# A change to a kernel

A Trainium2 kernel in Tile for eight cores. Each change is traced through the code before it is run; then its result is given, and at the end why.

## The inputs

From the reference program:

~~~python
D_MODEL = 1024
BATCH = 1
SEQ = 2048
DEPTH = 1
CTX_LEN = 256
GRID_W = 64
CHUNK = 128
ROWS_PER_CHUNK = CHUNK // GRID_W
GM_HEADS = 8
GM_HEAD_DIM = 128
GM_WIDTH = GM_HEADS * GM_HEAD_DIM
SSD_HEADS = 16
SSD_HEAD_DIM = 64
SSD_WIDTH = SSD_HEADS * SSD_HEAD_DIM
SSD_STATE = 128
SSD_GROUPS = 2
SSD_HPG = SSD_HEADS // SSD_GROUPS
SSD_CONV = 5
SSD_CHUNK = 128
CONV_CH = SSD_WIDTH + 2 * SSD_GROUPS * SSD_STATE
SSD_IN_WIDTH = SSD_WIDTH + CONV_CH + 2 * SSD_HEADS
MIX_WIDTH = GM_WIDTH + SSD_WIDTH
IN_WIDTH = 2 * GM_WIDTH + SSD_IN_WIDTH
FFN_HIDDEN = -(-8 * D_MODEL // (3 * 256)) * 256
N_MOD = 6
EPS = 1e-6
kernel_name = "hybrid_gmlp_ssd_dit_block"
_first_inputs = setup_float32
_narrow_inputs = setup_float32
~~~

The reference program's inputs, by name, type and shape, before any split over the cores:

~~~text
x: bfloat16 [1, 2048, 1024]
c: bfloat16 [1, 1024]
ctx: bfloat16 [1, 256, 1024]
c_ctx: bfloat16 [1024]
w_ada: bfloat16 [1, 1024, 6144]
b_ada: bfloat16 [1, 6144]
norm1_w: bfloat16 [1, 1024]
w_in: bfloat16 [1, 1024, 4640]
gm_norm_w: bfloat16 [1, 1024]
gm_ws: bfloat16 [1, 8, 128, 128]
gm_bs: bfloat16 [1, 8, 128]
conv_w: bfloat16 [1, 5, 1536]
conv_b: bfloat16 [1, 1536]
ssd_A_log: bfloat16 [1, 2, 16]
ssd_dt_bias: bfloat16 [1, 2, 16]
ssd_D: bfloat16 [1, 16]
ssd_norm_w: bfloat16 [1, 1024]
w_out: bfloat16 [1, 2048, 1024]
norm2_w: bfloat16 [1, 1024]
ffn_w13: bfloat16 [1, 1024, 5632]
ffn_w2: bfloat16 [1, 2816, 1024]
final_norm_w: bfloat16 [1024]
~~~

## The kernel

This version passes the check below. Parts that the changes do not touch are left out, as marked.

~~~python
import concourse.bass as bass
import concourse.tile as tile
from concourse import mybir
from concourse.libnrt import PhysicalAddress, get_dma_mask_from_physical, logical_to_physical_core_id
from concourse.kernels.custom_comms.mesh import tile_mesh_allgather_device, tile_mesh_alltoall_device
F32 = mybir.dt.float32
BF = mybir.dt.bfloat16
I32 = mybir.dt.int32
AF = mybir.ActivationFunctionType
ALU = mybir.AluOpType
AX = mybir.AxisListType
RG = [list(range(8))]
EPS = 1e-6
ds = bass.ds
def input_shard_spec():
    return {}
def kernel(tc, ins, outs):
    nc = tc.nc
    V, S, T, P = nc.vector, nc.scalar, nc.tensor, nc.gpsimd
    out = outs[0]
    x = ins["x"][:, :, :].rearrange("b t d -> (b t) d")
    ctx = ins["ctx"][:, :, :].rearrange("b t d -> (b t) d")
# ... lines 23 to 27 left out
    PEB = (1, 3, 5, 8, 9, 10, 11)
    pid = nc.sync.partition_id()
    pidv = nc.vector.partition_id()
    from contextlib import ExitStack
    with ExitStack() as st, nc.allow_non_contiguous_dma(reason="param slices"):
        const = st.enter_context(tc.tile_pool(name="const", bufs=1))
        wp = st.enter_context(tc.tile_pool(name="wp", bufs=7))
        qp = st.enter_context(tc.tile_pool(name="qp", bufs=1))
        small = st.enter_context(tc.tile_pool(name="small", bufs=2))
        psum = st.enter_context(tc.tile_pool(name="psum", bufs=1, space=bass.MemoryType.PSUM))
        def mm():
            return psum.tile([128, 512], F32, tag="mm", name="mm", bufs=2)
        def pj():
            return psum.tile([128, 512], F32, tag="pj", name="pj", bufs=2)
        def trp(shape, dt=BF, tag="tr"):
            return psum.tile(shape, dt, tag=tag, name="trp", bufs=2 if tag == "op" else 1)
        def yps():
            return psum.tile([128, 512], F32, tag="y", name="yps", bufs=1)
        def ops():
            return psum.tile([128, 512], F32, tag="op", name="ops", bufs=2)
        ssd = st.enter_context(tc.tile_pool(name="ssd", bufs=1))
        def q4(shape, dt, name):
            return qp.tile(shape, dt, tag="q4", name=name, bufs=8)
        def q2(shape, dt, name):
            return qp.tile(shape, dt, tag="q2", name=name, bufs=11)
        def w8(shape, name):
            return wp.tile(shape, BF, tag="w8", name=name)
        def after(later, earlier, sync=False):
            tc.add_manual_dep(later.ins, earlier.ins.name,
                              mybir.DependencyInfo(mybir.DependencyClass.Sync if sync else mybir.DependencyClass.NoSync,
                                                   mybir.DependencyReason.DATA), reason="order")
        def load(dst, src, dep=None, eng=None):
            i = (eng or nc.sync).dma_start(out=dst, in_=src)
            if dep is not None:
                after(i, dep, True)
            return i
        def wload(src, kind, dep=None):
            t = w8([128, 8, 512], kind)
            load(t[:], src, dep=dep)
            return t
        junk = const.tile([1, 4], F32, name="junk")
        def arrived(ap):
            return P.tensor_copy(out=junk[:, 0:1], in_=ap)
        def rows(eng, t, r0, name, n):
            a = ins[name]
            nd = len(a.shape)
            a = a[tuple(slice(None) for _ in range(nd))]
            if nd == 3:
                a = a.rearrange("a b c -> (a b c)")
            elif nd == 2:
                a = a.rearrange("a b -> (a b)")
            eng.dma_start(out=t[r0:r0 + n, :], in_=a.rearrange("(r c) -> r c", c=128))
        def feat_t(xns, kk, tag):
            tp = trp([128, 4, 256], tag=tag)
            for i in range(2):
                for k in range(4):
                    T.transpose(tp[:, k, i * 128:(i + 1) * 128], xns[i][:, (kk * 4 + k) * 128:(kk * 4 + k + 1) * 128], ident[:])
            return tp
        def feat_e(tp, kk, v, dst, off):
            for k in range(4):
                q = kk * 4 + k
                if kk:
                    S.activation(out=dst[:, q, off:off + 256], in_=tp[:, k], func=AF.Identity, scale=scs[:, v, q:q + 1], bias=shs[:, v, q:q + 1])
                else:
                    V.tensor_scalar(out=dst[:, q, off:off + 256], in0=tp[:, k], scalar1=scs[:, v, q:q + 1], scalar2=shs[:, v, q:q + 1], op0=ALU.mult, op1=ALU.add)
        last_r = [None]
        def rstd_of(ms, p=128, order=None):
            w = ms.shape[1]
            r = small.tile([128, 16], F32, tag="rr", name="rr", bufs=3)
            i = S.activation(out=r[0:p, 0:w], in_=ms, func=AF.Ln, bias=epsb[0:p])
            if order is not None:
                after(i, order)
            last_r[0] = S.activation(out=r[0:p, 0:w], in_=r[0:p, 0:w], func=AF.Exp, scale=-0.5)
            return r[0:p, 0:w]
        def rstd_v(ms, fill=()):
            w = ms.shape[1]
            fill = iter(fill)
            t = small.tile([128, 4, 16], F32, tag="rp", name="rp", bufs=3)
# ... lines 106 to 112 left out
            for _ in range(2):
                if w == 1:
                    V.tensor_scalar(out=b, in0=y, scalar1=y, scalar2=xe, op0=ALU.mult, op1=ALU.mult)
                else:
                    V.tensor_tensor(out=a, in0=y, in1=y, op=ALU.mult)
                    next(fill, None)
# ... lines 119 to 125 left out
        def sumsq(src, dst, p=128):
            sq = small.tile([128, 1024], BF, tag="sqj", name="sqj", bufs=1)
            S.activation(out=sq[0:p], in_=src, func=AF.Square, scale=1.0 / 32, accum_out=dst)
        def rms_tok(src):
            ssq = small.tile([128, 1], F32, tag="ssq", name="ssq", bufs=2)
            sumsq(src, ssq[:])
            r = rstd_v(ssq[:])
            xn = small.tile([128, 1024], BF, tag="xn", name="xn", bufs=3)
            V.tensor_scalar(out=xn[:], in0=src, scalar1=r, scalar2=None, op0=ALU.mult)
            return xn
        def conv_tap0(src, w, b):
            acc = small.tile([128, 256], F32, tag="cacc", name="cacc", bufs=3)
            S.activation(out=acc[:], in_=src[:, 0:256], func=AF.Identity, scale=w[:, 0], bias=b)
            return acc
        def conv_taps(acc, src, w):
            for j in range(1, 5):
                V.scalar_tensor_tensor(out=acc[:], in0=src[:, j:j + 256], scalar=w[:, j], in1=acc[:], op0=ALU.mult, op1=ALU.add)
        with tc.manual_schedule():
            S.preload_act_table_set("natural_log_exp_and_others")
            PB = const.tile([128, 128], BF, name="PB")
            PA = const.tile([128, 128], BF, name="PA")
# ... lines 147 to 151 left out
            ones = const.tile([128, 128], BF, name="ones")
            identf = small.tile([128, 128], F32, tag="xn", name="identf", bufs=3)
# ... lines 154 to 156 left out
            ident = const.tile([128, 128], BF, name="ident")
            V.tensor_copy(out=ident[:], in_=identf[:])
            epsb = const.tile([128, 1], F32, name="epsb")
            V.memset(epsb[:], EPS)
            hm = const.tile([128, 8, 4], F32, name="hm")
# ... lines 162 to 164 left out
            wa1 = w8([128, 8, 256], "wa1")
            load(wa1[:], ins["w_ada"][:, :, :].rearrange("o (k p) n -> p (o k) n", p=128)[:, :, ds(pid * 256, 256)])
            xt = []
            for i in range(2):
                t = q2([128, 1024], BF, f"x{i}")
                load(t[:], x[ds(pid * 256 + i * 128, 128), :])
                xt.append(t)
            ba = const.tile([2, 6, 128], BF, name="ba")
            b_ada3 = ins["b_ada"][:, :].rearrange("o (m r c) -> o m r c", m=6, r=8)
            for v in range(2):
                load(ba[v:v + 1, 0:2, :].rearrange("o m c -> o (m c)"), ins["b_ada"][:, ds(pid * 256, 256)])
            load(ba[0:1, 2:6], b_ada3[:, 2:6, ds(pid, 1), :].rearrange("o m r c -> o m (r c)"))
            xh = small.tile([4, 1024], BF, tag="xn", name="xh", bufs=3)
            x3 = x.rearrange("(c t) d -> c t d", c=8)
            load(xh[0:2], x3[ds((pid + 7) % 8, 1), 254:256, :].rearrange("c t d -> (c t) d"))
            load(xh[2:4], x3[ds((pid + 1) % 8, 1), 0:2, :].rearrange("c t d -> (c t) d"))
            wdt = const.tile([128, 8, 32], BF, name="wdt")
            load(wdt[:], w_in[:, :, 4608:4640])
            wx0 = w8([128, 8, 512], "wxx")
            load(wx0[:, :, 0:256], w_in[:, :, 3072:3328])
            bcs = const.tile([128, 80], BF, name="bcs")
# ... lines 186 to 191 left out
            for op, pat, cm in ((ALU.is_ge, 1, -1), (ALU.is_ge, -1, 1), (ALU.is_gt, -1, 1), (ALU.is_gt, 1, -1)):
                m = const.tile([128, 128], BF, name=f"mask{len(masks)}")
# ... lines 194 to 198 left out
            sil = const.tile([128, 2, 8], BF, name="sil")
            den = const.tile([128, 16], F32, name="den")
            V.tensor_scalar(out=den[:], in0=pbt_ps[:, 0:16], scalar1=-80.0, scalar2=None, op0=ALU.max)
            S.activation(out=den[:], in_=den[:], func=AF.Exp, scale=-1.0)
            V.tensor_scalar(out=den[:], in0=den[:], scalar1=1.0, scalar2=None, op0=ALU.add)
            V.reciprocal(out=den[:], in_=den[:])
# ... lines 205 to 207 left out
            PAT = const.tile([128, 80], F32, name="PAT")
# ... lines 209 to 211 left out
            Ab = const.tile([128, 32], F32, name="Ab")
            S.activation(out=Ab[:], in_=bcs[:, 32:64], func=AF.Exp)
            a1 = mm()
            for k in range(8):
                T.matmul(a1[0:2, 0:256], lhsT=sil[:, :, k], rhs=wa1[:, k, :], start=(k == 0), stop=(k == 7))
            a1s = const.tile([2, 256], BF, name="a1s")
# ... lines 218 to 223 left out
            for i in range(2):
                t = q2([128, 1024], BF, f"ct{i}")
                load(t[:], ctx[i * 128:(i + 1) * 128, :])
                ct.append(t)
# ... lines 228 to 235 left out
            ssx = small.tile([128, 2], F32, tag="ssx", name="ssx", bufs=1)
# ... lines 237 to 239 left out
            ssh = small.tile([128, 1], F32, tag="ssq", name="ssh", bufs=2)
# ... lines 241 to 243 left out
            for i in range(2):
                xn = small.tile([128, 1024], BF, tag="xn", name="xn", bufs=3)
                V.tensor_scalar(out=xn[:], in0=xt[i][:], scalar1=rx[:, i:i + 1], scalar2=None, op0=ALU.mult)
                xns.append(xn)
            V.tensor_scalar(out=xh[:], in0=xh[:], scalar1=rh, scalar2=None, op0=ALU.mult)
            mE = []
            for mk in (le, ge):
                t = const.tile([128, 128, 8], BF, name=f"mE{len(mE)}")
                mE.append(t)
            hT = q4([128, 8, 260], BF, "hT")
            m1p = psum.tile([128, 32], BF, tag="mm", name="m1p", bufs=2)
# ... lines 255 to 258 left out
            shs = const.tile([128, 2, 8], F32, name="shs")
            scs = const.tile([128, 2, 8], F32, name="scs")
# ... lines 261 to 264 left out
            hp = psum.tile([128, 8, 4], BF, tag="mm", name="hp", bufs=2)
# ... lines 266 to 269 left out
            ht1 = small.tile([128, 8, 4], F32, tag="ht1", name="ht1", bufs=1)
            hmd = const.tile([128, 1, 4], F32, name="hmd")
# ... lines 272 to 279 left out
            wcx = w8([128, 8, 256], "wcx")
            load(wcx[:, :, 0:128], w_in[:, :, ds(pid * 128 + 3072, 128)])
            load(wcx[:, :, 128:256], w_in[:, :, ds((pid // 4) * 128 + 4096, 128)])
            wa2 = w8([128, 8, 4, 128], "wa2")
            for m in range(4):
                load(wa2[:, :, m], w_ada[:, :, 2 + m, ds(pid, 1), :].rearrange("p k r c -> p k (r c)"))
            wz = [wload(w_in[:, :, 2048 + n * 512:2560 + n * 512], "wz") for n in range(2)]
            wsn = q2([128, 8, 128], BF, "wsn")
            load(wsn[:], ins["gm_ws"][:, :, :, :].rearrange("o h t s -> t (o h) s"))
            bsb = q2([128, 8, 128], BF, "bsb")
            load(bsb[:].rearrange("p h t -> p (h t)"), ins["gm_bs"][:, :, :].rearrange("o h t -> o (h t)").broadcast_to([128, 1024]))
            ssdwb = q2([128, 1024], BF, "ssdwb")
            load(ssdwb[:], ins["ssd_norm_w"][:, :].broadcast_to([128, 1024]))
            def dt_proj(lhs, ps=mm):
                dp = ps()
                for i in range(2):
                    for k in range(8):
                        T.matmul(dp[:, i * 32:(i + 1) * 32], lhsT=lhs(k, i), rhs=wdt[:, k, :], start=(k == 0), stop=(k == 7))
                return dp
            def dt_soft(dp, nm, order=None):
                raw = small.tile([128, 2, 32], F32, tag="raw", name="raw", bufs=1)
                V.tensor_tensor(out=raw[:], in0=dp[:, 0:64].rearrange("p (c h) -> p c h", c=2), in1=bcs[:, None, 0:32].broadcast_to([128, 2, 32]), op=ALU.add)
                na = small.tile([128, 2, 32], F32, tag="na", name="na", bufs=1)
                V.scalar_tensor_tensor(out=na[:], in0=raw[:], scalar=-1.0, in1=raw[:], op0=ALU.mult, op1=ALU.min)
                i = S.activation(out=na[:], in_=na[:], func=AF.Exp)
                if order is not None:
                    after(i, order)
                S.activation(out=na[:], in_=na[:], func=AF.Ln, bias=1.0)
                dt = ssd.tile([128, 2, 32], F32, name=f"dt_{nm}")
                V.scalar_tensor_tensor(out=dt[:], in0=raw[:], scalar=0.0, in1=na[:], op0=ALU.max, op1=ALU.add)
                a = ssd.tile([128, 2, 32], F32, name=f"a_{nm}")
                V.scalar_tensor_tensor(out=a[:], in0=dt[:], scalar=-1.0, in1=Ab[:, None, :].broadcast_to([128, 2, 32]), op0=ALU.mult, op1=ALU.mult)
                ah = ssd.tile([128, 2, 32], BF, name=f"ah_{nm}")
                V.tensor_copy(out=ah[:], in_=a[:])
                al = ssd.tile([128, 2, 32], BF, name=f"al_{nm}")
                V.tensor_tensor(out=al[:], in0=a[:], in1=ah[:], op=ALU.subtract)
                return dt, ah, al
            def dt_decays(dt, ah, al, nm, ps=mm):
                de = ps()
                def acc(col, n, terms):
                    tot = 2 * len(terms)
                    q = 0
                    for (m, c, h0) in terms:
                        for src in (ah, al):
                            T.matmul(de[:, col:col + n], lhsT=m[:], rhs=src[:, c, h0:h0 + n], start=(q == 0), stop=(q == tot - 1))
                            q += 1
                acc(0, 16, [(gt, 0, 0), (ones, 1, 0)])
# ... lines 327 to 340 left out
                dec = ssd.tile([128, n], F32, name=f"dec_{nm}")
                i = S.activation(out=dec[:], in_=de[:, 0:n], func=AF.Exp)
                wc = ssd.tile([128, 2, 32], BF, name=f"wc_{nm}")
                V.tensor_tensor(out=wc[:], in0=dt[:], in1=dec[:, 0:64].rearrange("p (c h) -> p c h", c=2), op=ALU.mult)
                return dec, wc, i
            xbcT = ssd.tile([128, 12, 256], BF, name="xbcT")
            xtok = q4([128, 2, 64, 16], BF, "xtok")
            Btok = ssd.tile([128, 2, 2, 128], BF, name="Btok")
# ... lines 349 to 351 left out
            def gated(i):
                if gate[0] is not None:
                    after(i, gate[0])
                return i
            def weighted(c, wcol, g, name, eng=V):
                xw = ssd.tile([128, 64, 8], BF, tag="xw", name=name, bufs=16)
                i = eng.tensor_tensor(out=xw[:], in0=xtok[:, c, :, g * 8:(g + 1) * 8], in1=wcol[:, None, g * 8:(g + 1) * 8].broadcast_to([128, 64, 8]), op=ALU.mult)
                gated(i)
                return xw
            def weigh(g):
                return [[weighted(c, wc[:, c, d * 16:(d + 1) * 16], g, "xw") for c in range(2)] for d in range(2)]
            def state(g):
                for d in range(2):
                    sp = ops()
                    for c in range(2):
                        T.matmul(sp[:], lhsT=Btok[:, c, g], rhs=xws[g][d][c][:], start=(c == 0), stop=(c == 1))
                    o = sndb[:, 4 * g:4 * g + 4, d * 128:(d + 1) * 128].rearrange("p o (h e) -> p h o e", h=2)
                    i = sp[:].rearrange("p (e o h) -> p h o e", o=4, h=2)
                    for h in range(2):
                        if d == 0:
                            S.copy(out=o[:, h], in_=i[:, h])
                        else:
                            gate[0] = V.tensor_copy(out=o[:, h], in_=i[:, h])
            state_of = {}
            def c_proj(n, b):
                p = (mm, pj)[n % 2]()
                for k in range(8):
                    T.matmul(p[:, 0:260], lhsT=wxx[b // 4][:, k, (b % 4) * 128:(b % 4 + 1) * 128] if b < 8 else wbc[:, k, (b - 8) * 128:(b - 7) * 128], rhs=hT[:, k, :], start=(k == 0), stop=(k == 7))
                state_of[b] = p
                if b in PEB:
                    raw = small.tile([128, 260], BF, tag="craw", name="craw", bufs=2)
                    S.copy(out=raw[:], in_=p[:, 0:260])
                    state_of[b] = raw
                else:
                    acc = conv_tap0(p, convw[:, :, b:b + 1], convb[:, b:b + 1])
                    conv_taps(acc, p, convw[:, :, b:b + 1])
                    state_of[b] = acc
            def c_taps(b):
                if b in PEB:
                    p2 = ops()
                    for j in range(5):
                        T.matmul(p2[:, 0:256], lhsT=diag[PEB.index(b)][:, j], rhs=state_of[b][:, j:j + 256], start=(j == 0), stop=(j == 4))
                    state_of[b] = p2
            def c_silu(b):
                if b in PEB:
                    return S.activation(out=xbcT[:, b], in_=state_of[b][:, 0:256], func=AF.Silu, bias=convb[:, b:b + 1])
                return S.activation(out=xbcT[:, b], in_=state_of[b][:], func=AF.Silu)
            def c_tok(n, b):
                if b >= 10:
                    return
                tp = trp([128, 2, 128], tag=("tr", "y")[n % 2])
                for c in range(2):
                    T.transpose(tp[:, c], xbcT[:, b, c * 128:(c + 1) * 128], ident[:])
                if b < 8:
                    S.copy(out=xtok[:, :, :, 2 * b:2 * b + 2].rearrange("p c e h -> p c h e"), in_=tp[:].rearrange("p c (h e) -> p c h e", h=2))
                else:
                    S.copy(out=Btok[:, :, b - 8, :], in_=tp[:])
            def hstep():
                return [ssd.tile([128, 2, 64], F32, tag=f"Hs{d}", name="Hs", bufs=3) for d in range(2)]
            def cx_proj(i):
                p = (mm, pj)[i]()
                for k in range(8):
                    T.matmul(p[:, 0:256], lhsT=wcx[:, k, i * 128:(i + 1) * 128], rhs=hcT[:, k, :], start=(k == 0), stop=(k == 7))
                pad = ssd.tile([128, 260], F32, tag="pad", name=f"pad{i}", bufs=2)
                V.memset(pad[:, 0:2], 0.0)
                V.memset(pad[:, 258:260], 0.0)
                S.copy(out=pad[:, 2:258], in_=p[:, 0:256])
                state_of["c", i] = (pad, conv_tap0(pad, ccw[:, 0:5, i:i + 1], ccw[:, 5, i:i + 1]))
            def cx_conv():
                for j in range(1, 5):
                    for i in range(2):
                        pad, acc = state_of["c", i]
                        V.scalar_tensor_tensor(out=acc[:], in0=pad[:, j:j + 256], scalar=ccw[:, j, i:i + 1], in1=acc[:], op0=ALU.mult, op1=ALU.add)
            def cx_silu(i):
                cxT = ssd.tile([128, 256], BF, name=f"cxT{i}")
                r = S.activation(out=cxT[:], in_=state_of["c", i][1][:], func=AF.Silu)
                state_of["c", i] = cxT
                return r
            ctok = []
            def cx_tok(i):
                tp = trp([128, 2, 128], tag=("tr", "y")[i])
                for c in range(2):
                    T.transpose(tp[:, c], state_of["c", i][:, c * 128:(c + 1) * 128], ident[:])
                tk = ssd.tile([128, 2, 128], BF, name=f"ctok{i}")
                S.copy(out=tk[:], in_=tp[:])
                ctok.append(tk)
            hcT = q4([128, 8, 256], BF, "hcT")
            ccw = ssd.tile([128, 6, 2], F32, name="ccw")
# ... lines 440 to 443 left out
            for n in range(len(order) + 4):
                if n < len(order):
                    c_proj(n, order[n])
                if n == 1:
                    ssc = small.tile([128, 2], F32, tag="ssc", name="ssc", bufs=1)
# ... lines 449 to 498 left out
        cbm = ssd.tile([128, 2, 4, 128], BF, name="cbm")
        for d, mk in ((0, le), (1, ge)):
            V.tensor_tensor(out=cbm[:, d], in0=cbp[:].rearrange("p (q t) -> p q t", q=4), in1=mk[:, None, :].broadcast_to([128, 4, 128]), op=ALU.mult)
        wl = ssd.tile([128, 2, 16], BF, name="wl")
        V.tensor_tensor(out=wl[:, 0], in0=dt[:, 0, 0:16], in1=dec[:, 96:112], op=ALU.mult)
        V.tensor_tensor(out=wl[:, 1], in0=dt[:, 1, 16:32], in1=dec[:, 112:128], op=ALU.mult)
        dtb = ssd.tile([128, 2, 32], BF, name="dtb")
        V.tensor_copy(out=dtb[:], in_=dt[:])
# ... lines 507 to 510 left out
        V.tensor_copy(out=mE[0][:], in_=le[:].unsqueeze(2).broadcast_to([128, 128, 8]))
        V.tensor_copy(out=mE[1][:], in_=ge[:].unsqueeze(2).broadcast_to([128, 128, 8]))
        ams = {}
        def am_of(c, g):
            for d in range(2):
                t = ssd.tile([128, 128, 8], BF, tag="am", name="am", bufs=6)
                V.tensor_tensor(out=t[:], in0=mE[d][:], in1=ah[:, c, None, d * 16 + g * 8:d * 16 + g * 8 + 8].broadcast_to([128, 128, 8]), op=ALU.mult)
                ams[c, g, d] = t
# ... lines 519 to 525 left out
        a2s = const.tile([1, 2, 128], BF, name="a2s")
# ... lines 527 to 533 left out
        m2s = const.tile([128, 2], BF, name="m2s")
        V.tensor_copy(out=m2s[:], in_=m2[:, 0:2])
        g2 = q4([1, 8, 256], BF, "g2")
        tile_mesh_allgather_device(tc, g2[:], a2s[:].rearrange("p m c -> p (m c)"), "R p f -> S p R f", replica_groups=RG)
        m2r = const.tile([128, 8, 2], BF, name="m2r")
        tile_mesh_allgather_device(tc, m2r[:], m2s[:], "R p f -> S p R f", replica_groups=RG)
        sz = [q2([128, 1024], BF, f"sz{i}") for i in range(2)]
        for n in range(2):
            for i in range(2):
                p = pj()
                for k in range(8):
                    T.matmul(p[:], lhsT=hT[:, k, 2 + i * 128:130 + i * 128], rhs=wz[n][:, k], start=(k == 0), stop=(k == 7))
                silus.append(S.activation(out=sz[i][:, n * 512:(n + 1) * 512], in_=p[:], func=AF.Silu))
        exp_set = S.preload_act_table_set("natural_log_exp_and_others")
        for i in silus:
# ... lines 549 to 552 left out
        PBT = const.tile([128, 32], F32, name="PBT")
        V.tensor_copy(out=PBT[:], in_=pbt2_ps[:, 0:32])
        gmw, n2w = PBT[:, 16:24], PBT[:, 24:32]
        wsT = q2([128, 8, 128], BF, "wsT")
        tp = trp([128, 8, 128], tag="y")
        for h in range(8):
            T.transpose(tp[:, h], wsn[:, h], ident[:])
        V.tensor_copy(out=wsT[:], in_=tp[:])
        with tc.manual_schedule():
            Es = {}
            def G(c, g):
                r = []
                for q in range(2):
                    p = mm()
                    for d, mk in ((0, gt), (1, lt)):
                        T.matmul(p[:], lhsT=mk[:], rhs=ams[c, g, d][:, :, q * 4:q * 4 + 4].rearrange("p t h -> p h t"), start=(d == 0), stop=(d == 1))
                    r.append(p)
                Es[c, g] = r
            def E(c, g):
                t = ssd.tile([128, 8, 128], BF, tag="E", name="E", bufs=4)
                for q in range(2):
                    S.activation(out=t[:, q * 4:q * 4 + 4].rearrange("p h t -> p (h t)"), in_=Es[c, g][q][:], func=AF.Exp)
                Es[c, g] = t
            vps = {}
            def v_proj(i, n):
                p = vps[i, n] = pj()
                for k in range(8):
                    T.matmul(p[:], lhsT=hT[:, k, 2 + i * 128:130 + i * 128], rhs=wv[n][:, k], start=(k == 0), stop=(k == 7))
# ... lines 581 to 588 left out
            cwd = ssd.tile([128, 2, 2, 2], BF, name="cwd")
# ... lines 590 to 592 left out
            for d in range(2):
                sp = ops()
                for c in range(2):
                    cw = small.tile([128, 2, 64], BF, tag="cw", name="cw", bufs=4)
# ... lines 597 to 607 left out
            for s in range(8):
                Hn = hstep() if s < 7 else None
                for d in range(2):
                    c = s if d == 0 else 7 - s
                    P.tensor_copy(out=hsnd[:, c, d * 128:(d + 1) * 128], in_=Hs[d][:].rearrange("p h e -> p (h e)"))
                    if s < 7:
# ... lines 614 to 622 left out
            for q, (c, d) in enumerate(edges):
                t = ssd.tile([128, 16, 64], BF, tag="hx", name="hx", bufs=2)
# ... lines 625 to 630 left out
            vss = small.tile([128, 16], F32, tag="vss", name="vss")
            for i in range(2):
                vg = small.tile([128, 1024], BF, tag="xn", name="vg", bufs=3)
                for n in range(2):
                    if i or n:
                        v_proj(i, n)
                    S.activation(out=vg[:, n * 512:(n + 1) * 512], in_=vps[i, n][:], func=AF.Gelu_apprx_tanh)
                sq = small.tile([128, 1024], BF, tag="sqj", name="vsq", bufs=1)
                for h in range(8):
                    S.activation(out=sq[:, h * 128:(h + 1) * 128], in_=vg[:, h * 128:(h + 1) * 128], func=AF.Square, scale=128 ** -0.5, accum_out=vss[:, i * 8 + h:i * 8 + h + 1])
                vgs.append(vg)
            Ms = {}
            for c in range(2):
                for g in range(2):
                    M = ssd.tile([128, 8, 128], BF, tag="M", name="M", bufs=4)
# ... lines 646 to 649 left out
            mixB = q4([128, 8, 256], BF, "mixB")
            yD = [q2([128, 1024], BF, f"yD{c}") for c in range(2)]
            vn = [q2([128, 8, 128], BF, f"vn{i}") for i in range(2)]
            def u_head(h):
                p = pj()
                for k in range(8):
                    T.matmul(p[:, 0:256], lhsT=wu[h // 4][:, k, (h % 4) * 128:(h % 4 + 1) * 128], rhs=hT[:, k, 2:258], start=(k == 0), stop=(k == 7))
                S.activation(out=mixA[:, h], in_=p[:, 0:256], func=AF.Gelu_apprx_tanh)
            def y_diag(c, g, tag):
                xdt, xD = xwt[c, g]
                p = trp([128, 512], F32, tag)
                T.matmul(p[:].rearrange("p (h e) -> p h e", h=8), lhsT=ident[:], rhs=xD[:].rearrange("p e h -> p h e"), start=True, stop=False, skip_group_check=True)
                for hh in range(8):
                    for d in range(2):
                        T.matmul(p[:, hh * 64:(hh + 1) * 64], lhsT=Ms[c, g][d][:, hh], rhs=xdt[d][:, :, hh], start=False, stop=(hh == 7 and d == 1), skip_group_check=True)
                S.copy(out=yD[c][:, g * 512:(g + 1) * 512], in_=p[:])
            def v_norm(i):
                for h in range(8):
                    S.activation(out=vn[i][:, h], in_=vgs[i][:, h * 128:(h + 1) * 128], func=AF.Identity, scale=rv[:, i * 8 + h:i * 8 + h + 1])
            def edges_of():
                while sps:
                    q, g, sp = sps.pop(0)
                    c, d = edges[q]
                    t = hx[1 - c, d]
                    yield V.tensor_tensor(out=t[:, g * 8:(g + 1) * 8], in0=sp[:].rearrange("p (e h) -> p h e", h=8), in1=t[:, g * 8:(g + 1) * 8], op=ALU.add)
            def edge_mm(q):
                for g in range(2):
                    sp = mm()
                    T.matmul(sp[:], lhsT=Btok[:, edges[q][0], g], rhs=xwl[q, g][:], start=True, stop=True)
                    sps.append((q, g, sp))
            sps = []
            u_head(0)
            y_diag(0, 0, "y")
            u_head(1)
            y_diag(0, 1, "tr")
            u_head(2)
            rv = rstd_v(vss[:])
            v_norm(0)
            y_diag(1, 0, "y")
            edge_mm(1)
            u_head(3)
            y_diag(1, 1, "tr")
            u_head(4)
            v_norm(1)
            for _ in edges_of():
                pass
            edge_mm(0)
            for _ in edges_of():
                pass
            u_head(5)
            ggs, gss = [], []
            yps_ = {}
            def y_off_mm(c, g, tags):
                for d in range(2):
                    p = psum.tile([128, 512], F32, tag=tags[d], name="yo", bufs=2 if tags[d] in ("mm", "pj", "op") else 1)
                    T.matmul(p[:], lhsT=xbcT[:, 10 + g, c * 128:(c + 1) * 128],
                             rhs=hx[c, d][:, g * 8:(g + 1) * 8, :] if (c, d) in hx else hrc[:, g * 4:(g + 1) * 4, d * 128:(d + 1) * 128], start=True, stop=True)
                    yps_[c, g, d] = p
            def y_off(c):
                gg = small.tile([128, 1024], BF, tag="xn", name="gg", bufs=3)
                ggs.append(gg)
                gss.append(small.tile([128, 2], F32, tag="gss", name="gss"))
                yys = {}
                for g in range(2):
                    yd = yD[c][:, g * 512:(g + 1) * 512]
                    for d in range(2):
                        yy = ssd.tile([128, 512], BF, tag="xw", name="yy", bufs=16)
                        o = 160 + 32 * c + 16 * d + 8 * g
                        yield V.tensor_tensor(out=yy[:].rearrange("p (h e) -> p h e", h=8), in0=yps_[c, g, d][:].rearrange("p (h e) -> p h e", h=8),
                                              in1=dec[:, o:o + 8].unsqueeze(2).broadcast_to([128, 8, 64]), op=ALU.mult)
                        if d == 0:
                            P.tensor_tensor(out=yd, in0=yy[:], in1=yd, op=ALU.add)
                        yys[g] = yy
                for g in range(2):
                    sl = slice(g * 512, (g + 1) * 512)
                    yield V.tensor_tensor(out=yys[g][:], in0=yys[g][:], in1=yD[c][:, sl], op=ALU.add)
                    V.tensor_tensor(out=gg[:, sl], in0=yys[g][:], in1=sz[c][:, sl], op=ALU.mult)
                    sq = small.tile([128, 1024], BF, tag="sqj", name="sqj", bufs=1)
                    S.activation(out=sq[:, 0:512], in_=gg[:, sl], func=AF.Square, scale=512 ** -0.5, accum_out=gss[c][:, g:g + 1])
            def mix(h):
                p2 = mm()
                for i in range(2):
                    T.matmul(p2[:, i * 128:(i + 1) * 128], lhsT=vn[i][:, h], rhs=wsT[:, h], start=True, stop=True)
                mx = small.tile([128, 2, 128], BF, tag="mx", name="mx", bufs=2)
                yield V.scalar_tensor_tensor(out=mx[:], in0=p2[:, 0:256].rearrange("p (i t) -> p i t", i=2), scalar=gmw[:, h:h + 1],
                                       in1=bsb[:, None, h, :].broadcast_to([128, 2, 128]), op0=ALU.mult, op1=ALU.add)
                P.tensor_tensor(out=mixA[:, h], in0=mx[:].rearrange("p i t -> p (i t)"), in1=mixA[:, h], op=ALU.mult)
            def g_scale(c, fill=()):
                r = rstd_v(gss[c][:], fill)
                for g in range(2):
                    sl = slice(g * 512, (g + 1) * 512)
                    V.scalar_tensor_tensor(out=ggs[c][:, sl], in0=ggs[c][:, sl], scalar=r[:, g:g + 1], in1=ssdwb[:, sl], op0=ALU.mult, op1=ALU.mult)
            def g_turn(c):
                for g in range(2):
                    tp = trp([128, 4, 128], tag=("tr", "y")[g])
                    for k in range(4):
                        T.transpose(tp[:, k], ggs[c][:, g * 512 + k * 128:g * 512 + (k + 1) * 128], ident[:])
                    S.copy(out=mixB[:, g * 4:g * 4 + 4, c * 128:(c + 1) * 128], in_=tp[:])
            def out_half(i, o, half, ks=range(8)):
                for k in ks:
                    for n in range(2):
                        T.matmul(o[n][:], lhsT=(mixA, mixB)[half][:, k, i * 128:(i + 1) * 128], rhs=wo[half][n][:, k], start=(half == 0 and k == 0), stop=(half == 1 and k == 7))
            gb = q4([128, 2, 1024], BF, "gb")
            def gates(m):
                for n in range(2):
                    p = pj()
                    T.matmul(p[:].rearrange("p (r c) -> p r c", r=4), lhsT=ones[0:1, :], rhs=g2[:, n * 4:(n + 1) * 4, m * 128:m * 128 + 128], start=True, stop=True)
                    S.copy(out=gb[:, m, n * 512:(n + 1) * 512], in_=p[:])
            y_off_mm(0, 0, ("mm", "mm"))
            y_off_mm(0, 1, ("op", "op"))
            y_off_mm(1, 0, ("y", "tr"))
            u_head(6)
            u_head(7)
            y0, y1 = y_off(0), y_off(1)
            for _ in range(4):
                next(y0)
            opt = [[ops(), ops()], None]
            def mix_out():
                for h in range(11):
                    if h < 8:
                        yield from mix(h)
                    if h >= 3:
                        out_half(0, opt[0], 0, (h - 3,))
            mixes = mix_out()
            for _ in range(3):
                next(mixes)
                next(y0, None)
            gates(0)
            next(mixes)
            def fill():
                for _ in range(2):
                    yield next(mixes)
                    yield next(y1)
                yield from mixes
                gates(1)
                y_off_mm(1, 1, ("mm", "mm"))
            g_scale(0, fill())
            opt[1] = [pj(), pj()]
            out_half(1, opt[1], 0)
            for _ in y1:
                pass
            g_turn(0)
            out_half(0, opt[0], 1)
            sh2 = const.tile([128, 8], F32, name="sh2")
            sc2 = const.tile([128, 8], F32, name="sc2")
            g_scale(1)
            V.tensor_copy(out=sh2[:], in_=m2r[:, :, 0])
            V.scalar_tensor_tensor(out=sc2[:], in0=m2r[:, :, 1], scalar=1.0, in1=n2w, op0=ALU.add, op1=ALU.mult)
            g_turn(1)
            out_half(1, opt[1], 1)
        h2T = q4([128, 8, 256], BF, "h2T")
        x1 = []
        for i in range(2):
            t = q4([128, 1024], F32, f"x1_{i}")
            op = opt[i]
            for n in range(2):
                V.tensor_tensor(out=t[:, n * 512:(n + 1) * 512], in0=op[n][:], in1=gb[:, 0, n * 512:(n + 1) * 512], op=ALU.mult)
                V.tensor_tensor(out=t[:, n * 512:(n + 1) * 512], in0=t[:, n * 512:(n + 1) * 512], in1=xt[i][:, n * 512:(n + 1) * 512], op=ALU.add)
            x1.append(t)
            xn = rms_tok(t[:])
            for kk in range(2):
                tp = trp([128, 4, 128], tag=("tr", "y")[kk])
                for k in range(4):
                    T.transpose(tp[:, k], xn[:, (kk * 4 + k) * 128:(kk * 4 + k + 1) * 128], ident[:])
                for k in range(4):
                    q = kk * 4 + k
                    o = h2T[:, q, i * 128:(i + 1) * 128]
                    if kk:
                        S.activation(out=o, in_=tp[:, k], func=AF.Identity, scale=sc2[:, q:q + 1], bias=sh2[:, q:q + 1])
                    else:
                        V.tensor_scalar(out=o, in0=tp[:, k], scalar1=sc2[:, q:q + 1], scalar2=sh2[:, q:q + 1], op0=ALU.mult, op1=ALU.add)
        fnw = q2([128, 1024], BF, "fnw")
        load(fnw[:], ins["final_norm_w"][:].rearrange("(o d) -> o d", o=1).broadcast_to([128, 1024]), None, S)
        act = [q4([128, 8, 256], BF, "act") for _ in range(3)]
        wf = []
        for q in range(11):
            t = w8([128, 8, 2, 256], "wf")
            for half in range(2):
                nc.sync.dma_start(out=t[:, :, half], in_=w13[:, :, half * 2816 + q * 256:half * 2816 + q * 256 + 256])
            wf.append(t)
        w2t = []
        for q in range(6):
            n = min(4, 22 - 4 * q)
            t = w8([128, 4, 1024], "w2")
            nc.sync.dma_start(out=t[:, 0:n, :], in_=w2[:, q * 4:q * 4 + n, :])
            w2t.append(t)
        FIRST = 10
        steps = [(j, i * 128, i * 128 + 128) for i in range(2) for j in range(FIRST)] + [(j, 0, 256) for j in range(FIRST, 22)]
        for q, (j, lo, hi) in enumerate(steps):
            t = wf[j // 2]
            p = ((mm, ops) if lo == 0 and hi == 128 else (mm, pj))[q % 2]()
            for half in range(2):
                for k in range(8):
                    T.matmul(p[:, half * 256:half * 256 + hi - lo], lhsT=t[:, k, half, (j % 2) * 128:(j % 2 + 1) * 128], rhs=h2T[:, k, lo:hi], start=(k == 0), stop=(k == 7))
            sg = small.tile([128, 256], BF, tag="sg", name="sg")
            si = S.activation(out=sg[:, 0:hi - lo], in_=p[:, 0:hi - lo], func=AF.Silu)
            V.tensor_tensor(out=act[j // 8][:, j % 8, lo:hi], in0=p[:, 256:256 + hi - lo], in1=sg[:, 0:hi - lo], op=ALU.mult)
        exp_set3 = S.preload_act_table_set("natural_log_exp_and_others")
        after(exp_set3, si)
        ev0 = [w8([128, 4, 1024], "ev")] + [q4([128, 2, 1024], BF, "ev") for _ in range(2)]
        obs = []
        for i in range(2):
            cuts = [(0, 512, ops), (512, 1024, ops)] if i == 0 else [(0, 512, ops), (512, 768, ops), (768, 1024, mm)]
            x2 = x1[i]
            xf = small.tile([128, 1024], BF, tag="xn", name="xf", bufs=3)
            ob = q2([128, 1024], BF, "ob")
            ssq = small.tile([128, 4], F32, tag="fss", name="fss")
            last = len(cuts) - 1
            for n, (lo, hi, bank) in enumerate(cuts):
                w = hi - lo
                pp = bank()
                for j in range(22):
                    T.matmul(pp[:, 0:w], lhsT=act[j // 8][:, j % 8, i * 128:(i + 1) * 128], rhs=w2t[j // 4][:, j % 4, lo:hi], start=(j == 0), stop=(j == 21))
                sl = slice(lo, hi)
                pg = ssd.tile([128, 512], F32, tag="am", name="pg", bufs=6)
                V.tensor_tensor(out=pg[:, 0:w], in0=pp[:, 0:w], in1=gb[:, 1, sl], op=ALU.mult)
                V.tensor_tensor(out=x2[:, sl], in0=pg[:, 0:w], in1=x2[:, sl], op=ALU.add)
                sq = small.tile([128, 1024], BF, tag="sqj", name="sqj", bufs=1)
                S.activation(out=sq[:, 0:w], in_=x2[:, sl], func=AF.Square, scale=1.0 / 32, accum_out=ssq[:, n:n + 1])
                if n < last:
                    V.tensor_scalar(out=ssq[:, 3:4], in0=ssq[:, n:n + 1], scalar1=ssq[:, 3:4] if n else EPS, scalar2=None, op0=ALU.add)
                V.tensor_tensor(out=xf[:, sl], in0=x2[:, sl], in1=fnw[:, sl], op=ALU.mult)
            bq = ssq[:, last:last + 1]
            li = S.activation(out=bq, in_=bq, func=AF.Ln, bias=ssq[:, 3:4])
            after(li, exp_set3)
            S.activation(out=bq, in_=bq, func=AF.Exp, scale=-0.5)
            V.tensor_scalar(out=ob[:, 0:704], in0=xf[:, 0:704], scalar1=bq, scalar2=None, op0=ALU.mult)
            S.activation(out=ob[:, 704:1024], in_=xf[:, 704:1024], func=AF.Identity, scale=bq)
            obs.append(ob)
        ev1 = [None] + [q2([128, 1024], BF, f"ev{q}") for q in range(1, 8)]
        land = [[ev0[0][:, q, :] if q < 4 else ev0[q // 2 - 1][:, q % 2, :] for q in range(8)], [None] + [e[:] for e in ev1[1:]]]
        shared = [e[:] for e in ev0 + ev1[1:]]
        groups = [[(1, 4), (4, 6), (6, 8)], [(q, q + 1) for q in (1, 2, 4, 5, 6, 3, 7)]]
        outv = out[0].rearrange("(r i p) d -> i p r d", r=8, i=2)
        with tc.collective(replica_groups=RG, shared_outs=shared, sems=10) as cc:
            for arm in tc.SwitchCoreId(engines=[mybir.EngineType.Pool, mybir.EngineType.SP], n=128):
                rank = arm.logical % 8
                base = arm.logical - rank
                phys = [logical_to_physical_core_id(base + q, arm.node_id_4) for q in range(8)]
                masks8 = [get_dma_mask_from_physical(phys[q], phys[0]) for q in range(8)]
                dst = PhysicalAddress.from_phys(phys[0], node_id=arm.node_id_4)
                if not rank:
                    cc.wait_entry_barrier(synchronizes=shared)
                for i in range(2):
                    if not rank:
                        nc.sync.dma_start(out=outv[i][:, 0], in_=obs[i][:])
                    for q, (lo, hi) in enumerate(groups[i]):
                        sem = cc.sems[3 * i + q]
                        if lo <= rank < hi:
                            cc.remote_dma(land[i][rank], obs[i][:], remote_sem=sem, pid=dst.pnc, routing_id=dst.rid, dma_engine_mask=masks8[rank])
                        elif not rank:
                            inc = sum(bin(masks8[r]).count("1") for r in range(lo, hi))
                            if i == 0:
                                e = ev0[0][:, lo:hi, :] if lo < 4 else ev0[lo // 2 - 1][:]
                                cc.wait_inc(sem, inc, acquire=[e])
                                nc.sync.dma_start(out=outv[i][:, lo:hi], in_=e)
                            else:
                                cc.wait_inc(sem, inc, acquire=[ev1[lo][:]])
                                nc.sync.dma_start(out=outv[i][:, lo], in_=ev1[lo][:])
~~~

## The check

Each version is built for the chip and then run in the instruction-level simulator with its race detector on. The run must end, and the outputs must be finite and agree with the reference within bounds. A version can fail by a data race, a semaphore race, a deadlock, NaN or inf, wrong values, a read of memory that it has not written, or a refusal by the build. The simulator fills memory that was never written with NaN and refuses most reads of bytes that still belong to an earlier tile. Tile gives a tile its slot at its first write; tiles of one tag take their slots in the order in which the code first writes them, while other ready work may be reordered; a deadlock over slots is found when the kernel is built. The race detector takes semaphore waits and drains, with what follows from them, as order. Queue order serves between TensorE's matmuls and transposes, except in the row-tile case below; on another engine it does not order a compute instruction's write after an earlier compute instruction's read, whatever the distance. It also counts as data races, when nothing orders them, two engines on one PSUM bank and 32-partition quadrant, reads included; two matmuls from different row tiles of one tiling mode into one bank and quadrant; and two Pool instructions in which different Q7 cores both read or both write the same 16 partitions, the cores being counted from each operand's start partition. A wait on an engine's compute instruction covers its earlier compute instructions. Most reads of SBUF or PSUM bytes last written under another tensor's name are refused, padding included.

## Change 1, to the kernel above

~~~diff
--- before.py
+++ after.py
@@ -848,11 +848,12 @@
         after(exp_set3, si)
         ev0 = [w8([128, 4, 1024], "ev")] + [q4([128, 2, 1024], BF, "ev") for _ in range(2)]
         obs = []
+        HEAD = 768
         for i in range(2):
             cuts = [(0, 512, ops), (512, 1024, ops)] if i == 0 else [(0, 512, ops), (512, 768, ops), (768, 1024, mm)]
             x2 = x1[i]
-            xf = small.tile([128, 1024], BF, tag="xn", name="xf", bufs=3)
-            ob = q2([128, 1024], BF, "ob")
+            ob = q2([128, 1024], BF, "ob") if i == 0 else q2([128, 1056], BF, "ob")
+            xf = ob if i else small.tile([128, 1024], BF, tag="xn", name="xf", bufs=3)
             ssq = small.tile([128, 4], F32, tag="fss", name="fss")
             last = len(cuts) - 1
             for n, (lo, hi, bank) in enumerate(cuts):
@@ -872,17 +873,22 @@
             bq = ssq[:, last:last + 1]
             li = S.activation(out=bq, in_=bq, func=AF.Ln, bias=ssq[:, 3:4])
             after(li, exp_set3)
-            S.activation(out=bq, in_=bq, func=AF.Exp, scale=-0.5)
-            V.tensor_scalar(out=ob[:, 0:704], in0=xf[:, 0:704], scalar1=bq, scalar2=None, op0=ALU.mult)
-            S.activation(out=ob[:, 704:1024], in_=xf[:, 704:1024], func=AF.Identity, scale=bq)
+            if i == 0:
+                S.activation(out=bq, in_=bq, func=AF.Exp, scale=-0.5)
+                V.tensor_scalar(out=ob[:, 0:704], in0=xf[:, 0:704], scalar1=bq, scalar2=None, op0=ALU.mult)
+                S.activation(out=ob[:, 704:1024], in_=xf[:, 704:1024], func=AF.Identity, scale=bq)
+            else:
+                rstd = ob[:, 1024:1026].bitcast(F32)
+                S.activation(out=rstd, in_=bq, func=AF.Exp, scale=-0.5)
+                V.tensor_scalar(out=ob[:, HEAD:1024], in0=ob[:, HEAD:1024], scalar1=rstd, scalar2=None, op0=ALU.mult)
             obs.append(ob)
-        ev1 = [None] + [q2([128, 1024], BF, f"ev{q}") for q in range(1, 8)]
+        ev1 = [None] + [q2([128, 1056], BF, f"ev{q}") for q in range(1, 8)]
         land = [[ev0[0][:, q, :] if q < 4 else ev0[q // 2 - 1][:, q % 2, :] for q in range(8)], [None] + [e[:] for e in ev1[1:]]]
         shared = [e[:] for e in ev0 + ev1[1:]]
         groups = [[(1, 4), (4, 6), (6, 8)], [(q, q + 1) for q in (1, 2, 4, 5, 6, 3, 7)]]
         outv = out[0].rearrange("(r i p) d -> i p r d", r=8, i=2)
         with tc.collective(replica_groups=RG, shared_outs=shared, sems=10) as cc:
-            for arm in tc.SwitchCoreId(engines=[mybir.EngineType.Pool, mybir.EngineType.SP], n=128):
+            for arm in tc.SwitchCoreId(engines=[mybir.EngineType.Pool, mybir.EngineType.SP, mybir.EngineType.DVE], n=128):
                 rank = arm.logical % 8
                 base = arm.logical - rank
                 phys = [logical_to_physical_core_id(base + q, arm.node_id_4) for q in range(8)]
@@ -892,11 +898,14 @@
                     cc.wait_entry_barrier(synchronizes=shared)
                 for i in range(2):
                     if not rank:
-                        nc.sync.dma_start(out=outv[i][:, 0], in_=obs[i][:])
+                        if i:
+                            V.tensor_scalar(out=obs[1][:, 0:HEAD], in0=obs[1][:, 0:HEAD], scalar1=obs[1][:, 1024:1026].bitcast(F32), scalar2=None, op0=ALU.mult)
+                        nc.sync.dma_start(out=outv[i][:, 0], in_=obs[i][:, 0:1024])
                     for q, (lo, hi) in enumerate(groups[i]):
                         sem = cc.sems[3 * i + q]
                         if lo <= rank < hi:
-                            cc.remote_dma(land[i][rank], obs[i][:], remote_sem=sem, pid=dst.pnc, routing_id=dst.rid, dma_engine_mask=masks8[rank])
+                            for c0, c1 in ([(0, 1024)], [(0, HEAD), (HEAD, 1026)])[i]:
+                                cc.remote_dma(land[i][rank][:, c0:c1], obs[i][:, c0:c1], remote_sem=sem, pid=dst.pnc, routing_id=dst.rid, dma_engine_mask=masks8[rank])
                         elif not rank:
                             inc = sum(bin(masks8[r]).count("1") for r in range(lo, hi))
                             if i == 0:
@@ -904,5 +913,7 @@
                                 cc.wait_inc(sem, inc, acquire=[e])
                                 nc.sync.dma_start(out=outv[i][:, lo:hi], in_=e)
                             else:
-                                cc.wait_inc(sem, inc, acquire=[ev1[lo][:]])
-                                nc.sync.dma_start(out=outv[i][:, lo], in_=ev1[lo][:])
+                                e = ev1[lo]
+                                cc.wait_inc(sem, 2 * inc, acquire=[e[:, 0:1026]])
+                                V.tensor_scalar(out=e[:, 0:HEAD], in0=e[:, 0:HEAD], scalar1=e[:, 1024:1026].bitcast(F32), scalar2=None, op0=ALU.mult)
+                                nc.sync.dma_start(out=outv[i][:, lo], in_=e[:, 0:1024])
~~~

### Trace

1. The hunks in order.
   - `HEAD = 768` is a Python constant.
   - `ob` for i=1 becomes `[128, 1056]` BF in tag q2 (11 slots), and `xf` for i=1 is `ob` itself, so the second `xf` of tag "xn" goes.
   - For i=1, Exp writes fp32 into `ob[:, 1024:1026].bitcast(F32)`. DVE scales `ob[:, 768:1024]`, and the two writes of a separate, fully scaled `ob` go.
   - `ev1[1..7]` become `[128, 1056]`.
   - `SwitchCoreId` gains DVE.
   - Rank 0 scales `obs[1][:, 0:768]` on DVE inside its arm and stores columns 0:1024.
   - Senders issue one remote DMA for i=0 and two for i=1, on the same semaphore.
   - Rank 0 waits `2 * inc`, scales `e[:, 0:768]` on DVE, then stores.

2. Slots of q2. A slot grows from 2048 to 1056·2 = 2112 bytes, a multiple of 32, so 11 slots add 704 bytes per partition. Lines of allocations are left out, so no total can be formed. First writes keep their order: fnw, ob0, ob1, ev1 to ev7. Is a slot missing at the end? Ten tiles are live in eleven slots. The older ones, among them sz, yD, vn, ssdwb, x0 and x1, have their last readers before the last loop. None of those readers depends on ob1, so no cycle over slots forms.

3. Tag "xn". One request fewer after the two `rms_tok` tiles; xf for i=0 is the last. Fewer requests cannot add a wait.

4. The i=1 arithmetic. The cuts are (0,512), (512,768), (768,1024). Each runs `V.tensor_tensor(out=xf[:, sl], in0=x2[:, sl], in1=fnw[:, sl], op=ALU.mult)`, so all of `ob[:, 0:1024]` holds x2·fnw in BF. That is the rounding the old xf had. Ln puts its result in `bq`, and Exp writes rstd to bytes 2048 to 2051. Is the start legal? Byte 2048 of a slot padded to 32 bytes is a multiple of 4, as the Trainium skill's SBUF page asks of an fp32 operand. `V.tensor_scalar` over `[:, 768:1024]` reads and writes the same addresses with an SBUF pointer scalar on the same start partition. The Vector page's overlap hazard concerns a partial overlap; here the overlap is exact. Exp to tensor_scalar crosses engines, and Tile puts the semaphore there.

5. What leaves a sender. For i=1, `[(0, HEAD), (HEAD, 1026)]` gives columns 0:768 (1536 bytes, unscaled) and 768:1026 (516 bytes: scaled tail plus rstd). Are all read bytes written under the name ob? 0:768 by the first two cuts, 768:1024 by the third and by the scaling, 1024:1026 by Exp. Columns 1026:1056 are written by nobody and read by nobody. The destinations `land[1][rank][:, c0:c1]` are disjoint, so the two DMAs need no order between them.

6. i=0 at the sender. The single pair (0, 1024) covers the full 1024 columns of `ev0[0][:, q, :]` or `ev0[q // 2 - 1][:, q % 2, :]`, as before. No index runs out.

7. Semaphores. Indices are 3·i+q: 0 to 2 for i=0, 3 to 9 for i=1, and `sems=10` covers them. For rank 1 at i=1, sem 3 receives two DMAs of popcount(mask) each, hence 2·inc; the wait is `2 * inc`. A middle trip (sem 6, rank 5) and the last (sem 9, rank 7) are the same. Can a mixed partial count pass the wait? The DMA page warns that two DMAs in flight on one semaphore break a wait for only part of the total. Here the wait is for the sum of everything ever sent to that semaphore, so it is met only when both have landed. Group 0 already sums several senders on one semaphore. Its wait of `inc` is unchanged, since i=0 still sends once per rank.

8. Rank 0 after the wait. `acquire=[e[:, 0:1026]]` covers both operands of the scaling, `e[:, 0:HEAD]` and the scalar in 1024:1026. DVE follows the acquire by Tile's dependency on e. The SP store reads `e[:, 0:1024]`: columns 0:768 from DVE, 768:1024 already scaled by the sender. Tail scaled once, head scaled once; no column is scaled twice or left out.

9. Rank 0's own rows. `obs[1][:, 0:HEAD]` is scaled in the arm, 768:1024 was scaled before it. The store follows the DVE write. Rank 0 never takes the remote branch, since every `lo` is at least 1, so no remote read of obs[1] meets this write on that core.

10. Across arms. Could Tile make the sending arm's read of `obs[1]` wait for the DVE write traced in arm 0, which a sender never executes? The old code shows a comparable crossing: arm 0 has SP reads of ev1 and arm 8 an acquire on the same ev1, on another core. That version runs, so such a crossing likely strands no core there, though its eight cores do not execute arm 8. The internals of the switch are not printed, so a small doubt remains for DVE. DVE is listed in `engines`, as it must be for the new instructions.

11. Order on rank 0. SP stores row block 0, then follows three i=0 waits; for i=1 each DVE scaling follows its acquire and each SP store follows that scaling. DVE never waits for a later SP store. No sender waits for rank 0's DVE. No cycle.

12. Bits in transit. The rstd travels as two BF elements inside columns 768:1026. Can the low half of an fp32 look like a BF NaN or inf? Yes: its eight exponent bits are all ones in about one case of 256, and there are 7·128 such values on the way. The DMA copies without a cast, as source and destination are both BF. The Trainium skill describes a plain copy as moving bytes, so the fp32 read back is exact, and no arithmetic reads those columns as BF. Outputs take only 0:1024. Whether the simulator tests the DMA payload for finite BF values is not visible in the lines; this stays a possible, not a shown, failure.

13. DVE beside Pool. The scaling may use a 2-port mode and hold off SWDGE descriptor generation; the SBUF page makes that a delay for the instruction's length, not an error. Each DVE instruction has one SBUF tensor input, so the Vector page's hang, which needs two starting in different quadrants, cannot start from them.

14. Weighing. No certain fault is found. The riskiest new access is DVE's read of `e[:, 1024:1026]` as fp32, closed by `cc.wait_inc(sem, 2 * inc, acquire=[e[:, 0:1026]])`. Remaining doubts rank as the finite check on the BF view of rstd, then the builder's handling of DVE in the switch, then 704 bytes of SBUF. A pass is the forecast.

Verdict before the run: it passes the check (chance of passing: 71 in 100).

### Result

The version produced NaN or inf.

~~~text
concourse.bass_interp.WorkerFailure: Worker process crashed during simulation: 3 (exit code 1), 4 (exit code 1), 5 (exit code 1), 6 (exit code 1)
Worker 3 raised bass_rust.NonfiniteError: ob_2535 has 1 nan elements, 0.0030281007751937986%
(The other workers' errors are in this exception's `raised`, and on stderr.)
~~~

## Trying a fix

Step 12 found this fault. `ob_2535` is one sender's `ob`; 1 NaN at 0.0030281% means 33024 elements, 128 × 258: the send of columns 768:1026, read as BF. A repair must send `rstd` as fp32; viewing both ends as F32 keeps one DMA and the count `2 * inc`.

~~~diff
--- before.py
+++ after.py
@@ -906,5 +906,8 @@
                         if lo <= rank < hi:
                             for c0, c1 in ([(0, 1024)], [(0, HEAD), (HEAD, 1026)])[i]:
-                                cc.remote_dma(land[i][rank][:, c0:c1], obs[i][:, c0:c1], remote_sem=sem, pid=dst.pnc, routing_id=dst.rid, dma_engine_mask=masks8[rank])
+                                d_ap, s_ap = land[i][rank][:, c0:c1], obs[i][:, c0:c1]
+                                if c0:
+                                    d_ap, s_ap = d_ap.bitcast(F32), s_ap.bitcast(F32)
+                                cc.remote_dma(d_ap, s_ap, remote_sem=sem, pid=dst.pnc, routing_id=dst.rid, dma_engine_mask=masks8[rank])
                         elif not rank:
                             inc = sum(bin(masks8[r]).count("1") for r in range(lo, hi))
~~~

The tail becomes 129 fp32 elements. The last is `rstd`; each other takes its exponent from its upper BF value, so finite BF data gives finite fp32. Rank 0's store still reads the tail as BF, so the finite check is kept there. Byte offsets 1536 and 2052 are multiples of 4, and no count changes. The risks are a bitcast of the landing slice and a fault on rank 0 that the early stop hid; both look smaller than the fault removed. Chance of passing: 80 in 100.

The patched version passed the check.

The pass shows that the send of columns 768:1026 is accepted with both ends viewed as F32; it was not run on a chip. The same bytes move, so the patch only quiets the check, and it gives up the test of the lower BF value of each pair at the send. "A repair must send `rstd` as fp32" is too strong: a finite BF high part plus a BF remainder would also avoid the NaN. No other printed send carries fp32 bytes as BF.

## Why change 1 failed

The rule that decides the case is that the simulator tests a DMA's source for finite values in the dtype of its access pattern, and it follows from the message's count. Before the change `rstd` stayed in `bq`, a column of the F32 tile `ssq`, and the sent `ob` held BF results alone.

On a chip only the checker objects: a copy without a cast moves bytes, and the receiver reads rstd as fp32.

The trace in hindsight. Step 12 reached the cause and then put it aside. It gave the odds, one in 256 over 7·128 values, and stopped at "this stays a possible, not a shown, failure". The multiplication was left undone: 896 / 256 is 3.5 expected hits, so, with the low bits taken as random, the chance that all seven senders escape is about 3%. What remained was whether a DMA source is examined. That was left as not visible, although the check lists NaN or inf among its failures. Step 14 therefore rested on the bytes arriving intact, which is true of the data and does not answer the check.

Step 11's "follows three i=0 waits" holds through SP's stores: by default `cc.wait_inc` holds no engine, but later accesses to the acquired buffers wait for the count, and each of the three stores reads such a buffer. The step 7 count of `2 * inc` stands, and the patched version still sends two DMAs per sender for i=1.

To carry over. When a change packs an fp32 value into columns of a BF tile, check every later access that reads those bytes as BF, DMA sources included, and multiply the one-in-256 odds by the number of values. Sending those columns through an F32 view keeps a finite packed value finite in the simulator's view.
